# A change to a kernel

A Trainium2 kernel in Tile. Each change is traced through the code before it is run; then its result is given, and at the end why.

## The inputs

From the reference program:

~~~python
D_MODEL = 1024
BATCH = 1
SEQ = 256
DEPTH = 2
N_HEADS = 16
HEAD_DIM = D_MODEL // N_HEADS
ROPE_DIM = HEAD_DIM // 4
ROPE_THETA = 500000.0
ATTN_SCALE = HEAD_DIM ** -0.5
DILATED_PAIRS = ((128, 1), (512, 4), (2048, 16))
N_DIL = len(DILATED_PAIRS)
BAND_BLOCK = 128
MOBA_BLOCK = 256
MOBA_TOPK = 3
MOBA_QCHUNK = 128
D_FF = 2816
CONV_WIDTH = 3
RMS_EPS = 1e-6
N_LAYERS_A = (DEPTH + 1) // 2
N_LAYERS_B = DEPTH // 2
kernel_name = "hybrid_dilated_moba_convffn"
_drawn_inputs = setup_inputs
def setup_inputs(seed: int = 0) -> dict:
    key = jax.random.key(seed)
    ks = jax.random.split(key, 16)
    hd_all = N_HEADS * HEAD_DIM
    def w(k, shape, fan_in):
        return jax.random.normal(k, shape, jnp.float32) * fan_in ** -0.5
    def gain(k, shape):
        return 1.0 + 0.1 * jax.random.normal(k, shape, jnp.float32)
    return {
        'x': jax.random.normal(ks[0], (BATCH, SEQ, D_MODEL), jnp.float32),
        'attn_norm': gain(ks[1], (DEPTH, D_MODEL)),
        'a_w_qkv': w(ks[2], (N_LAYERS_A, D_MODEL, 3 * N_DIL * hd_all), D_MODEL),
        'a_q_norm': gain(ks[3], (N_LAYERS_A, N_DIL, HEAD_DIM)),
        'a_k_norm': gain(ks[4], (N_LAYERS_A, N_DIL, HEAD_DIM)),
        'a_w_o': w(ks[5], (N_LAYERS_A, hd_all, D_MODEL), hd_all),
        'b_w_qkv': w(ks[6], (N_LAYERS_B, D_MODEL, 3 * hd_all), D_MODEL),
        'b_q_norm': gain(ks[7], (N_LAYERS_B, HEAD_DIM)),
        'b_k_norm': gain(ks[8], (N_LAYERS_B, HEAD_DIM)),
        'b_w_o': w(ks[9], (N_LAYERS_B, hd_all, D_MODEL), hd_all),
        'ffn_norm': gain(ks[10], (DEPTH, D_MODEL)),
        'ffn_w_up': w(ks[11], (DEPTH, D_MODEL, 2 * D_FF), D_MODEL),
        'ffn_conv_w': w(ks[12], (DEPTH, CONV_WIDTH, 2 * D_FF), CONV_WIDTH),
        'ffn_conv_b': 0.01 * jax.random.normal(ks[13], (DEPTH, 2 * D_FF), jnp.float32),
        'ffn_w_down': w(ks[14], (DEPTH, D_FF, D_MODEL), D_FF),
    }
def setup_inputs(seed=0):
    import zlib
    import numpy as np
    out = dict(_drawn_inputs(seed))
    spreads = {}
    factors = {'a_q_norm': 2.836,
     'a_k_norm': 2.823,
     'b_q_norm': 3.488,
     'b_k_norm': 3.897,
     'ffn_conv_b': 5.261}
    for name, (base, spread) in spreads.items():
        noise = np.random.default_rng([zlib.crc32(name.encode()), seed]).standard_normal(out[name].shape)
        drawn = base * np.exp(spread * noise) if base else spread * noise
        out[name] = __import__('jax').numpy.asarray(drawn.astype(out[name].dtype))
    for name, factor in factors.items():
        out[name] = (out[name] * factor).astype(out[name].dtype)
    return out
~~~

## The kernel

This version passes the check below.

~~~python
from contextlib import ExitStack
import numpy as np
import concourse.bass as bass
import concourse.tile as tile
from concourse import mybir
from concourse.masks import make_identity
from concourse._compat import with_exitstack
F32 = mybir.dt.float32
F32R = mybir.dt.float32r
I32 = mybir.dt.int32
AF = mybir.ActivationFunctionType
ALU = mybir.AluOpType
AX = mybir.AxisListType
P = 128
D = 1024
S = 256
NH = 16
HD = 64
NG = 3
DFF = 2816
NFB = DFF // P
PK = 8 + 128 + 128 + 2 * 8 * NFB
EPS = 1e-6
HS = 4
SW = HS * HD
NSEC = NH // HS
NEG = -1.0e30
PAIRS = ((128, 1), (512, 4), (2048, 16))
RAW, WB, QB, TB, AHEAD = 4, 8, 5, 6, 5
WARM = 4
SPARE = {152 + 3 * i + 2 for i in range(6)}
OUT_UNITS = ((0, 0), (0, 1), (1, 0), (1, 1), (0, 2), (1, 2), (0, 3), (1, 3))
OUT_ORDER = (((1, 0, 0, 1), (1, 1, 0, 1), (2, 0, 2, 3), (0, 1, 2), (1, 0, 4, 5), (0, 0, 6), (0, 0, 7), (0, 1, 3), (1, 1, 4),
              (1, 1, 5), (0, 1, 6), (0, 1, 7)),
             tuple((1, 0, u) for u in range(8)) + tuple((int(u < 6), 1, u) for u in range(8)))
def r32(ap):
    return ap.bitcast(F32)
class Stream:
    def __init__(self, nc, pool, srcs, spare):
        self.nc, self.pool, self.srcs, self.spare = nc, pool, srcs, spare
        self.raw, self.parts = [], []
        self.taken = self.free = self.done = 0
        self.gone = set()
    def load(self, n=RAW):
        while len(self.raw) < min(len(self.srcs), self.done + n):
            src = self.srcs[len(self.raw)]
            t = self.pool.tile(list(src.shape), F32, name="raw", bufs=RAW)
            if len(src.shape) > 3 and src.shape[2] > 1:
                for i in range(src.shape[1]):
                    self.nc.sync.dma_start(t[:, i], src[:, i])
            else:
                self.nc.sync.dma_start(t, src)
            self.raw.append(t)
    def start(self, n=1):
        for _ in range(n):
            if len(self.parts) < min(len(self.srcs), self.free + WB):
                raw = self.raw[len(self.parts)]
                hi = self.pool.tile(list(raw.shape), F32R, name="whi", bufs=WB)
                lo = self.pool.tile(list(raw.shape), F32R, name="wlo", bufs=WB)
                self.nc.scalar.activation(hi, raw, AF.Copy)
                self.parts.append((hi, lo))
    def finish(self, n=WB):
        while self.done < len(self.parts) and n > 0:
            n -= 1
            hi, lo = self.parts[self.done]
            e = self.nc.gpsimd if self.done in self.spare else self.nc.vector
            e.tensor_sub(lo, self.raw[self.done], r32(hi))
            self.done += 1
            self.load()
    def pump(self, n=1):
        self.start(n)
        self.finish()
    def take(self, n):
        while len(self.parts) < self.taken + n:
            k = len(self.parts)
            self.pump()
            assert len(self.parts) > k
        self.taken += n
        return [(i, *self.parts[i]) for i in range(self.taken - n, self.taken)]
    def release(self, *units):
        self.gone.update(u[0] for u in units)
        while self.free in self.gone:
            self.free += 1
@with_exitstack
def trunk_kernel(ctx, tc, x, a_w_qkv, a_w_o, b_w_qkv, b_w_o, ffn_norm, ffn_w_up, ffn_w_down, gains, pack, mask_a, mask_b,
                 out):
    nc = tc.nc
    cp = ctx.enter_context(tc.tile_pool(name="cp", bufs=1))
    wp = ctx.enter_context(tc.tile_pool(name="wp", bufs=1))
    bp = ctx.enter_context(tc.tile_pool(name="bp", bufs=1))
    sp = ctx.enter_context(tc.tile_pool(name="sp", bufs=1))
    ps = ctx.enter_context(tc.tile_pool(name="ps", bufs=1, space=bass.MemoryType.PSUM))
    ctx.enter_context(tc.manual_schedule())
    def qkv_cols(w, k0, nk, c0, n, stride):
        row = w.shape[1]
        return bass.AP(tensor=w.tensor, offset=w.offset + k0 * P * row + c0,
                       ap=[[row, P], [P * row, nk], [stride, n], [1, SW]])
    def qkv_units(w, ng):
        h3 = ng * NH * HD
        for sec in range(NSEC):
            for g in range(ng):
                c0 = g * NH * HD + sec * SW
                yield from (qkv_cols(w, 2 * u, 2, c0, 2, h3) for u in range(4))
            c0 = 2 * h3 + sec * SW
            if ng == 3:
                yield from (qkv_cols(w, 2 * u, 2, c0, 2, NH * HD) for u in range(4))
                c0 += 2 * NH * HD
            yield from (qkv_cols(w, 4 * u, 4, c0, 1, SW) for u in range(2))
    def out_units(w):
        wv = w.rearrange("(k p) n -> p k n", p=P)
        for n, u in OUT_UNITS:
            yield wv[:, 2 * u:2 * u + 2, n * 512:(n + 1) * 512]
    NPAIR = NFB // 2
    NT = 3
    DOWNS = {f: (2 * f - 4, 2 * f - 3) for f in range(2, NPAIR - NT + 2)}
    def ffn_units(l):
        wu = ffn_w_up[l].rearrange("(k p) n -> p k n", p=P)
        wd = ffn_w_down[l].rearrange("(b p) n -> p b n", p=P)
        for f in range(NPAIR):
            for j in range(2):
                c0 = j * DFF + f * 2 * P
                yield from (wu[:, 4 * h:4 * h + 4, c0:c0 + 2 * P] for h in range(2))
            yield from (wd[:, b, :] for b in DOWNS.get(f, ()))
        for b in range(NFB - 2 * NT, NFB):
            yield wd[:, b, :]
    ws = Stream(nc, wp, [u for l, (q, ng, o) in enumerate(((a_w_qkv[0], NG, a_w_o[0]), (b_w_qkv[0], 1, b_w_o[0])))
                         for it in (qkv_units(q, ng), out_units(o), ffn_units(l)) for u in it], SPARE)
    now = [0]
    first, pre, mid, post = {}, {}, {}, {}
    def at(table, dt, fn, *args):
        table.setdefault(now[0] + dt, []).append((fn, args))
    def turn(fn, pump=2):
        t = now[0]
        ws.start(min(pump, 1 if len(ws.parts) - ws.taken >= AHEAD else 2))
        for f, a in first.pop(t, ()):
            f(*a)
        ws.finish(1)
        for f, a in pre.pop(t, ()):
            f(*a)
        ws.finish()
        if fn is not None:
            fn()
        for f, a in post.pop(t, ()):
            f(*a)
        now[0] += 1
    xr = cp.tile([P, 2, D], F32, name="xr")
    def gain_row(l):
        g = cp.tile([P, D], F32, name="gain", bufs=1)
        nc.gpsimd.dma_start(g, ffn_norm[l:l + 1, :].to_broadcast([P, D]))
        return g
    def load_classes(c, h):
        cols = slice(h * 512, (h + 1) * 512)
        for a in range(2):
            nc.sync.dma_start(xr[a * 64:(a + 1) * 64, c, cols],
                              x[0].rearrange("(i a c) d -> a c i d", a=2, c=2)[a, c, :, cols])
    gn = cp.tile([P, 2, 8], F32, name="gn")
    load_classes(0, 0)
    nc.gpsimd.dma_start(gn, gains.rearrange("p (l k) -> p l k", l=2))
    ident = cp.tile([P, P], F32, name="ident")
    make_identity(nc, ident)
    ws.load(2)
    load_classes(0, 1)
    ws.load(4)
    for h in range(2):
        load_classes(1, h)
    pk = cp.tile([P, PK], F32, name="pk")
    nc.gpsimd.dma_start(pk, pack)
    mA = cp.tile([P, 768], F32, name="mA")
    nc.gpsimd.dma_start(mA, mask_a)
    mB = cp.tile([P, 384], F32, name="mB")
    nc.gpsimd.dma_start(mB, mask_b)
    gcol = pk[:, 0:8].rearrange("p (j g) -> p j g", j=2)
    tabs = [pk[:, 8 + 64 * l:72 + 64 * l].rearrange("p (c j d) -> p c j d", c=2, j=2) for l in range(2)]
    gbf = pk[:, 136:264].rearrange("p (m d) -> p m d", d=16)
    cwT = [pk[:, 264 + l * 176:440 + l * 176] for l in range(2)]
    CG = cp.tile([P, 2, 4, 2, 16], F32, name="CG")
    SG = cp.tile([P, 2, 4, 2, 16], F32, name="SG")
    for tab, m0, m1 in ((tabs[0], 0, 6), (tabs[1], 6, 8)):
        for c in range(2):
            n = m1 - m0
            g = gbf[:, m0:m1]
            o = CG[:, c].rearrange("p g j d -> p (g j) d")[:, m0:m1]
            nc.gpsimd.tensor_mul(o, tab[:, c, 0:1, :].to_broadcast([P, n, 16]), g)
            o = SG[:, c].rearrange("p g j d -> p (g j) d")[:, m0:m1]
            nc.gpsimd.tensor_mul(o[:, :, 0:8], tab[:, c, 1:2, 0:8].to_broadcast([P, n, 8]), g[:, :, 8:16])
            nc.gpsimd.tensor_mul(o[:, :, 8:16], tab[:, c, 1:2, 8:16].to_broadcast([P, n, 8]), g[:, :, 0:8])
    gqk = cp.tile([P, 4], F32, name="gqk")
    nc.gpsimd.tensor_mul(gqk, gcol[:, 0, :], gcol[:, 1, :])
    nc.gpsimd.memset(gqk[0:16, :], 1.0)
    nc.gpsimd.memset(gqk[64:80, :], 1.0)
    MAGIC = 1597463007.0
    def rsqrt_pool(ssq, scale, keep=None):
        e = nc.gpsimd
        n = ssq.shape[-1]
        def new(name, dt=F32):
            return sp.tile([P, 2 * HS], dt, name=name, bufs=2)[:, 0:n]
        v = new("rs_v")
        e.tensor_scalar(v, ssq, scale, EPS, op0=ALU.mult, op1=ALU.add)
        yi = new("rs_y", I32)
        e.tensor_scalar(yi, v.bitcast(I32), -0.5, MAGIC, op0=ALU.mult, op1=ALU.add)
        y = yi.bitcast(F32)
        for cubic in (True, False):
            t, s = new("rs_t"), new("rs_s")
            y2 = new("rs_y2") if cubic or keep is None else keep
            e.tensor_mul(t, y, y)
            e.tensor_mul(t, t, v)
            if cubic:
                e.tensor_scalar(s, t, 0.375, -1.25, op0=ALU.mult, op1=ALU.add)
                e.tensor_mul(s, s, t)
                e.tensor_scalar(s, s, 1.875, None, op0=ALU.add)
            else:
                e.tensor_scalar(s, t, -0.5, 1.5, op0=ALU.mult, op1=ALU.add)
            e.tensor_mul(y2, s, y)
            y = y2
        return y
    def rsqrt_rows(acc, scale):
        w = sp.tile([P, 4], F32, name="rn_v", bufs=2)
        nc.vector.tensor_scalar(w[:, 0:1], acc[:, 0:1], 64 * scale, 64 * EPS, op0=ALU.mult, op1=ALU.add)
        nc.vector.scalar_tensor_tensor(w[:, 1:2], acc[:, 1:2], 64 * scale, w[:, 0:1], op0=ALU.mult, op1=ALU.add)
        yi = sp.tile([P, 1], I32, name="rn_i", bufs=2)
        nc.vector.tensor_scalar(yi, w[:, 1:2].bitcast(I32), -0.5, MAGIC - 2.0 ** 31, op0=ALU.mult, op1=ALU.add)
        nc.vector.tensor_scalar_mul(w[:, 2:3], w[:, 1:2], 0.25)
        nc.vector.tensor_scalar_mul(w[:, 3:4], w[:, 1:2], 0.0625)
        y = yi.bitcast(F32)
        for i in range(3):
            t = sp.tile([P, 1], F32, name="rn_t", bufs=2)
            nc.vector.scalar_tensor_tensor(t, y, w[:, i + 1:i + 2], y, op0=ALU.mult, op1=ALU.mult)
            y2 = sp.tile([P, 1], F32, name="rn_y" if i < 2 else "rn_r", bufs=2 if i < 2 else 4)
            nc.vector.scalar_tensor_tensor(y2, t, -3.0, y, op0=ALU.add, op1=ALU.mult)
            y = y2
        return y
    class Norm:
        def __init__(self, dst, c):
            self.dst, self.c = dst, c
            self.acc = sp.tile([P, 2], F32, name="nacc", bufs=2)
        def square(self, h):
            junk = sp.tile([P, 512], F32, name="sq", bufs=2)
            nc.scalar.activation(junk, xr[:, self.c, h * 512:(h + 1) * 512], AF.Square,
                                 accum_out=self.acc[:, h:h + 1])
        def flip(self, src, name="acc", bufs=3):
            t = ps.tile([P, 512], F32, name=name, bufs=bufs)
            for k in range(4):
                nc.tensor.transpose(t[:, k * P:(k + 1) * P], src[:, k * P:(k + 1) * P], ident)
            return t
    class FullNorm(Norm):
        def __init__(self, dst, c, gain):
            super().__init__(dst, c)
            self.gain = gain
        def scale(self):
            r = rsqrt_rows(self.acc, 1.0 / D)
            self.xn = []
            for h in range(2):
                xn = bp.tile([P, 512], F32, name="qk", bufs=4)
                sl = slice(h * 512, (h + 1) * 512)
                nc.vector.scalar_tensor_tensor(xn, xr[:, self.c, sl], r, self.gain[:, sl], op0=ALU.mult, op1=ALU.mult)
                self.xn.append(xn)
        def transpose(self, h):
            split_T(self.dst, h * 4, 4, self.c, self.flip(self.xn[h]))
    class LateNorm(Norm):
        def __init__(self, dst, c, gain):
            super().__init__(dst, c)
            self.gain = gain
        def scale(self, pool=False):
            if pool:
                s = sp.tile([P, 1], F32, name="rn_s", bufs=2)
                nc.gpsimd.tensor_add(s, self.acc[:, 0:1], self.acc[:, 1:2])
                self.r = rsqrt_pool(s, 1.0 / D, sp.tile([P, 1], F32, name="rn_r", bufs=4))
            else:
                self.r = rsqrt_rows(self.acc, 1.0 / D)
        def transpose(self, h):
            t = self.flip(xr[:, self.c, h * 512:(h + 1) * 512], ("S", "PT")[self.c], 2)
            xg = bp.tile([P, 512], F32, name="qk", bufs=4)
            g = self.gain[:, h * 4:h * 4 + 4, None].to_broadcast([P, 4, P])
            nc.vector.tensor_mul(xg.rearrange("p (k t) -> p k t", k=4), t.rearrange("p (k t) -> p k t", k=4), g)
            split_T(self.dst, h * 4, 4, self.c, xg)
    def split_T(dst, k0, nk, c, src_ps, spread=False):
        if spread:
            d = dst[:, k0:k0 + nk].rearrange("p k j (i a c) -> p j c k a i", a=2, c=2)[:, :, c]
            hi, lo = d[:, 0], d[:, 1]
            s = src_ps[:, 0:nk * P].rearrange("p (k a i) -> p k a i", a=2, i=64)
        else:
            cs = slice(c * P, (c + 1) * P)
            hi, lo = dst[:, k0:k0 + nk, 0, cs], dst[:, k0:k0 + nk, 1, cs]
            s = src_ps[:, 0:nk * P].rearrange("p (k t) -> p k t", t=P)
        nc.scalar.activation(hi, s, AF.Copy)
        nc.vector.tensor_sub(lo, s, r32(hi))
    def new_T():
        return cp.tile([P, 8, 2, S], F32R, name="xT", bufs=2)
    def new_acc():
        return ps.tile([P, 512], F32, name="acc", bufs=3)
    def mm3(acc, T, k, c, hi, lo, first, last):
        cs = slice(c * P, (c + 1) * P)
        nc.tensor.matmul(acc, T[:, k, 0, cs], hi, start=first, stop=False)
        nc.tensor.matmul(acc, T[:, k, 1, cs], hi, start=False, stop=False)
        nc.tensor.matmul(acc, T[:, k, 0, cs], lo, start=False, stop=last)
    def attention(xT, norms, ng, g0, mask):
        dil = ng == 3
        moff = 3 * P if dil else P
        aT = new_T()
        def product(n, done):
            nk = 4 // n
            nu = 8 // nk
            box = {}
            def part(c, u):
                def go():
                    if c == 0:
                        box[u] = ws.take(2)
                    if u == 0:
                        box["acc"] = new_acc()
                    for i, (_, hi, lo) in enumerate(box[u]):
                        if i == 1:
                            for f, a in mid.pop(now[0], ()):
                                f(*a)
                        for kk in range(nk):
                            k = (u + i) * nk + kk
                            mm3(box["acc"][:, 0:n * SW], xT, k, c, hi[:, kk].rearrange("p j n -> p (j n)"),
                                lo[:, kk].rearrange("p j n -> p (j n)"), k == 0, k == 7)
                    if c == 1:
                        ws.release(*box[u])
                    if u + 2 == nu:
                        done(c, box["acc"])
                return go
            for c in range(2):
                for u in range(0, nu, 2):
                    yield part(c, u)
        def qk_block(g, res):
            res.append(None)
            def done(c, acc):
                qk = bp.tile([P, 512], F32, name="qk", bufs=4)
                nc.scalar.activation(qk, acc, AF.Copy, scale=norms[c].r)
                sq = sp.tile([P, 512], F32, name="sq", bufs=2)
                nc.scalar.activation(sq, acc, AF.Square, scale=norms[c].r)
                at(first, 1, head_sums, c, qk, sq)
            def head_sums(c, qk, sq):
                ssq = sp.tile([P, 8], F32, name="qssq", bufs=2)
                nc.vector.tensor_reduce(ssq, sq.rearrange("p (h d) -> p h d", d=HD), axis=AX.X, op=ALU.add)
                at(pre, 1, rotate, c, qk, rsqrt_pool(ssq, 1.0 / HD))
            def rotate(c, qk, rs):
                t3 = qk.rearrange("p (h d) -> p h d", d=HD)
                nc.vector.tensor_mul(t3, t3, rs[:, :, None].to_broadcast([P, 8, HD]))
                t4 = qk.rearrange("p (j h d) -> p j h d", j=2, d=HD)
                ra = sp.tile([P, 2, HS, 16], F32, name="ra", bufs=1)
                rb = sp.tile([P, 2, HS, 16], F32, name="rb", bufs=1)
                cg = CG[:, c, g0 + g]
                sg = SG[:, c, g0 + g]
                nc.vector.tensor_mul(ra, t4[:, :, :, 0:16], cg[:, :, None, :].to_broadcast([P, 2, HS, 16]))
                for lo_, hi_ in ((0, 8), (8, 0)):
                    nc.vector.tensor_mul(rb[:, :, :, lo_:lo_ + 8], t4[:, :, :, hi_:hi_ + 8],
                                         sg[:, :, None, lo_:lo_ + 8].to_broadcast([P, 2, HS, 8]))
                nc.vector.tensor_add(t4[:, :, :, 0:16], ra, rb)
                at(post, 1, transpose, c, qk)
            def transpose(c, qk):
                if c == 0:
                    if dil and g > 0:
                        res[g] = [bp.tile([P, 2, 2, P], F32R, name="t0", bufs=TB) for _ in range(2)]
                    elif dil:
                        res[g] = [bp.tile([P, 2, 2, S], F32R, name="kT", bufs=QB) for _ in range(2)]
                    else:
                        res[g] = (bp.tile([P, 2, 2, P], F32R, name="t0", bufs=TB),
                                  bp.tile([P, 2, 2, P], F32R, name="t0", bufs=TB),
                                  bp.tile([P, 2, 2, S], F32R, name="kT", bufs=QB))
                tp = new_acc()
                for i in range(4):
                    nc.tensor.transpose(tp[:, i * P:(i + 1) * P], qk[:, i * P:(i + 1) * P], ident)
                q = tp[:, 0:2 * P].rearrange("p (r t) -> p r t", r=2)
                k = tp[:, 2 * P:4 * P].rearrange("p (r t) -> p r t", r=2)
                gk = gqk[:, g0 + g:g0 + g + 1]
                cs = slice(c * P, (c + 1) * P)
                copies, subs = [], []
                def plain(t0):
                    copies.extend(((r32(t0[:, 0]), q, 1.0), (r32(t0[:, 1]), k, gk)))
                def split(hi, lo, src, scale):
                    copies.append((hi, src, 1.0 if scale is None else scale))
                    subs.append((hi, lo, src, scale))
                if dil and g > 0:
                    plain(res[g][c])
                elif dil:
                    qT, kT = res[g]
                    split(kT[:, :, 0, cs], kT[:, :, 1, cs], k, gk)
                    split(qT[:, :, 0, cs], qT[:, :, 1, cs], q, None)
                else:
                    t0, q1, kT = res[g]
                    split(kT[:, :, 0, cs], kT[:, :, 1, cs], k, gk)
                    if c == 0:
                        plain(t0)
                    else:
                        split(q1[:, 0], q1[:, 1], q, None)
                for o, src, scale in copies:
                    nc.scalar.activation(o, src, AF.Copy, scale=scale)
                at(first, 1, second_parts, subs)
            def second_parts(subs):
                for hi, lo, src, scale in subs:
                    if scale is None:
                        nc.vector.tensor_sub(lo, src, r32(hi))
                    else:
                        nc.vector.scalar_tensor_tensor(lo, src, scale, r32(hi), op0=ALU.mult, op1=ALU.subtract)
            yield from product(2, done)
        def v_block(n, res):
            def done(c, acc):
                rt = norms[c].r
                if n == 2 or not dil:
                    res[c] = [bp.tile([P, SW], F32, name="v1", bufs=4)]
                    nc.scalar.activation(res[c][0], acc[:, 0:SW], AF.Copy, scale=rt)
                if n == 2:
                    t = bp.tile([P, 2, SW], F32, name="v2", bufs=3)
                    res[c].append(t)
                    for a in range(2):
                        r = slice(a * 64, (a + 1) * 64)
                        nc.scalar.activation(t[r, a], acc[r, SW:2 * SW], AF.Copy, scale=rt[r])
                elif dil:
                    t = res[c][1]
                    for a in range(2):
                        r = slice(a * 64, (a + 1) * 64)
                        nc.scalar.activation(t[64 - a * 64:128 - a * 64, a], acc[r, 0:SW], AF.Copy, scale=rt[r])
            yield from product(n, done)
        O = {}
        def step_A(sec, c, heads, qkT, v):
            S2 = [ps.tile([P, 512], F32, name="S", bufs=2) for _ in range(2)]
            n = 3 * P if dil else (c + 1) * P
            cs = slice(c * P, (c + 1) * P)
            parts = ((0, 0), (1, 0), (0, 1))
            for i in range(0, len(heads), 2):
                two = [(S2[h % 2], i // 2 * n, slice(h % 2 * HD, h % 2 * HD + HD), h // 2) for h in heads[i:i + 2]]
                if not dil and c == 0:
                    t0 = qkT[0][0]
                    for s2, o, rows, pr in two:
                        nc.tensor.matmul(s2[:, o:o + n], r32(t0[rows, 0, pr]), r32(t0[rows, 1, pr]),
                                         start=True, stop=True)
                    continue
                for a, b in parts:
                    for s2, o, rows, pr in two:
                        q = qkT[0][0][rows, pr, a, cs] if dil else qkT[0][1][rows, a, pr]
                        k = qkT[0][-1][rows, pr, b]
                        nc.tensor.matmul(s2[:, o:o + S], q, k, start=(a + b == 0), stop=(b == 1))
                if dil:
                    for a in range(2):
                        r = slice(a * 64, (a + 1) * 64)
                        for j in range(2):
                            t = qkT[1 + (a + j) % 2][c]
                            for s2, o, rows, pr in two:
                                oj = o + S + j * 64
                                nc.tensor.matmul(s2[r, oj:oj + 64], r32(t[rows, 0, pr, r]), r32(t[rows, 1, pr, r]),
                                                 start=True, stop=True)
            at(first, 1, step_E, sec, c, heads, v, S2, n)
        def step_E(sec, c, heads, v, S2, n):
            den = sp.tile([P, 4], F32, name="den", bufs=2)
            sm = bp.tile([P, 768], F32, name="sm", bufs=2)
            mx = sp.tile([P, 4], F32, name="mx", bufs=2)
            nb_ = sp.tile([P, 4], F32, name="nbias", bufs=2)
            for i, h in enumerate(heads):
                sl = slice(i * n, (i + 1) * n)
                o = i // 2 * n
                nc.vector.tensor_tensor_reduce(
                    out=sm[:, sl], in0=S2[h % 2][:, o:o + n], in1=mask[:, c * moff:c * moff + n], op0=ALU.add,
                    op1=ALU.max, scale=1.0, scalar=-3.0e38, accum_out=mx[:, i:i + 1])
                nc.vector.tensor_scalar_mul(nb_[:, i:i + 1], mx[:, i:i + 1], -(HD ** -0.5))
                nc.scalar.activation(sm[:, sl], sm[:, sl], AF.Exp, bias=nb_[:, i:i + 1], scale=HD ** -0.5,
                                     accum_out=den[:, i:i + 1])
            at(first, 1, step_R, heads, sm, den, n)
            at(post, 1 if dil or sec < NSEC - 1 else 2, step_T, sec, c, heads, v, sm, n)
        def step_R(heads, sm, den, n):
            rd = sp.tile([P, 4], F32, name="rd", bufs=2)
            nc.vector.reciprocal(rd[:, 0:len(heads)], den[:, 0:len(heads)])
            for i in range(len(heads)):
                sl = slice(i * n, (i + 1) * n)
                nc.vector.tensor_scalar(sm[:, sl], sm[:, sl], rd[:, i:i + 1], None, op0=ALU.mult)
        def step_T(sec, c, heads, v, sm, n):
            tot = n * len(heads)
            Tp = [ps.tile([P, 512], F32, name="PT", bufs=2) for _ in range((tot + 511) // 512)]
            for b in range(tot // P):
                o = b % 4 * P
                nc.tensor.transpose(Tp[b // 4][:, o:o + P], sm[:, b * P:(b + 1) * P], ident)
            at(pre, 1, step_V, sec, c, heads, v, Tp, tot)
        def step_V(sec, c, heads, v, Tp, tot):
            pT = bp.tile([P, 768], F32, name="pT", bufs=2)
            for i, t in enumerate(Tp):
                w = min(512, tot - i * 512)
                nc.scalar.activation(pT[:, i * 512:i * 512 + w], t[:, 0:w], AF.Copy)
            at(post, 1, step_C, sec, c, heads, v, pT)
        def step_C(sec, c, heads, v, pT):
            if heads[0] == 0:
                O[sec, c] = ps.tile([P, 512], F32, name="O", bufs=1)
            nblk = 3 if dil else c + 1
            for i in range(0, len(heads), 2):
                blocks = [(b, slice(0, P), v[b][0]) for b in range(2 if dil else nblk)]
                if dil:
                    blocks[1:1] = [(2, slice(a * 64, a * 64 + 64), v[c][1][:, a]) for a in range(2)]
                for n, (b, q, vb) in enumerate(blocks):
                    for j, h in enumerate(heads[i:i + 2]):
                        o, p = h // 2 * P, ((i + j) * nblk + b) * P
                        nc.tensor.matmul(O[sec, c][j * HD:(j + 1) * HD, o + q.start:o + q.stop],
                                         vb[:, h * HD:(h + 1) * HD], pT[:, p + q.start:p + q.stop],
                                         start=(n == 0), stop=(n == len(blocks) - 1))
            if heads[-1] == HS - 1:
                at(first, 1, split_T, aT, sec * 2, 2, c, O[sec, c], dil)
        if dil:
            plan = [(13, 0, (0, 1)), (17, 0, (2, 3)), (22, 1, (0, 1)), (26, 1, (2, 3))]
            last = [(13, 0, (0, 1)), (14, 0, (2, 3)), (15, 1, (0, 1)), (16, 1, (2, 3))]
        else:
            plan = [(5, 0, (0, 1, 2, 3)), (7, 1, (0, 1)), (9, 1, (2, 3))]
            last = [(5, 0, (0, 1, 2, 3)), (9, 1, (0, 1)), (11, 1, (2, 3))]
        pumps = (0, 0) + 8 * (1,) if dil else (2, 0, 0, 2, 1, 2)
        for sec in range(NSEC):
            qk, v = [], [None, None]
            for s, c, heads in (plan if sec < NSEC - 1 else last):
                at(post, s + (1 if sec == 0 and ng == 1 and c == 1 else 0), step_A, sec, c, heads, qk, v)
            gens = [qk_block(g, qk) for g in range(ng)] + ([v_block(2, v)] if ng == 3 else []) + [v_block(1, v)]
            fns = [fn for gen in gens for fn in gen]
            lead = []
            if sec == 0:
                lead = fns[0:2] + (fns[4:5] if ng == 1 else [])
                fns = lead + fns[2:4] + fns[len(lead) + 2:]
            for i, fn in enumerate(fns):
                turn(fn, pumps[i] if sec == 0 and i < len(pumps) else 2)
        return aT
    def out_proj(l, aT, dst):
        gain = gain_row(l)
        acc, units = {}, {}
        norms = [FullNorm(dst, c, gain) for c in range(2)]
        def piece(c, *idx):
            def go():
                for n, u in idx:
                    if c == 0:
                        units[n, u] = ws.take(1)[0]
                    _, hi, lo = units[n, u]
                    if u == 0:
                        acc[c, n] = ps.tile([P, 512], F32, name="acc" if c == 0 else "S", bufs=3 - c)
                    for kk in range(2):
                        k = 2 * u + kk
                        mm3(acc[c, n], aT, k, c, hi[:, kk], lo[:, kk], k == 0, k == 7)
                    if c == 1:
                        ws.release(units[n, u])
                    if u == 3:
                        sl = xr[:, c, n * 512:(n + 1) * 512]
                        nc.vector.tensor_add(sl, acc[c, n], sl)
                        norms[c].square(n)
                        if n == 1:
                            norms[c].scale()
                            if c == 0:
                                at(post, 3, norms[c].transpose, 0)
                                at(post, 3, norms[c].transpose, 1)
            return go
        for pump, c, *us in OUT_ORDER[l]:
            turn(piece(c, *(OUT_UNITS[u] for u in us)), pump)
        at(mid, 1, norms[1].transpose, 0)
        at(post, 1, norms[1].transpose, 1)
    def ffn(xT, l, end):
        cw = cwT[l]
        dacc = []
        acts, dw = {}, {}
        st0 = [{"acc": ps.tile([P, 512], F32, name="PT", bufs=2)} for _ in range(2)]
        box = {}
        def first_up(c, j):
            def go():
                if c == 0:
                    box[j] = ws.take(2)
                if j == 0:
                    box["acc"] = new_acc()
                acc = box["acc"]
                for k in range(8):
                    if k == 4:
                        for f, a in mid.pop(now[0], ()):
                            f(*a)
                    _, hi, lo = box[j][k // 4]
                    mm3(acc[:, j * S:(j + 1) * S], xT, k, c, hi[:, k % 4], lo[:, k % 4], k == 0, k == 7)
                if c == 1:
                    ws.release(*box[j])
                if j == 1:
                    u = bp.tile([P, 512], F32, name="qk", bufs=4)
                    nc.scalar.activation(u, acc, AF.Copy)
                    at(post, 1, flip, c, u)
            return go
        def flip(c, u):
            for j in range(2):
                for e in range(2):
                    o = e * S + c * P
                    nc.tensor.transpose(st0[j]["acc"][:, o:o + P], u[:, j * S + e * P:j * S + e * P + P], ident)
            if c == 1:
                for j in range(2):
                    st0[j]["t"] = bp.tile([P, 512], F32, name="qk", bufs=4)
                    at(pre, 1 + 2 * j, conv, 0, j, st0[j])
        def up(f, j, e, st):
            def go():
                if e == 0:
                    st["u"], st["acc"] = ws.take(2), new_acc()
                    st["t"] = bp.tile([P, 512], F32, name="qk", bufs=4)
                o = st["acc"][:, e * S:(e + 1) * S]
                for k in range(8):
                    _, hi, lo = st["u"][k // 4]
                    es = slice(e * P, (e + 1) * P)
                    nc.tensor.matmul(o, hi[:, k % 4, es], xT[:, k, 0], start=(k == 0), stop=False)
                    nc.tensor.matmul(o, hi[:, k % 4, es], xT[:, k, 1], start=False, stop=False)
                    nc.tensor.matmul(o, lo[:, k % 4, es], xT[:, k, 0], start=False, stop=(k == 7))
                if e == 1:
                    ws.release(*st["u"])
                    at(first if f == NPAIR - 1 and j else pre, 1, conv, f, j, st)
            return go
        def conv(f, j, st):
            t = st["t"]
            us = [st["acc"][:, e * S:(e + 1) * S] for e in range(2)]
            ts = [t[:, e * S:(e + 1) * S] for e in range(2)]
            bs = [j * NFB + 2 * f + e for e in range(2)]
            for u, o, b in zip(us, ts, bs):
                nc.scalar.activation(o, u, AF.Identity, bias=cw[:, 132 + b:133 + b], scale=cw[:, 88 + b:89 + b])
            for d, first_tap in ((1, 44), (2, 0)):
                for u, o, b in zip(us, ts, bs):
                    nc.vector.scalar_tensor_tensor(o[:, d:S], u[:, 0:S - d], cw[:, first_tap + b:first_tap + b + 1],
                                                   o[:, d:S], op0=ALU.mult, op1=ALU.add)
            if j == 0:
                nc.scalar.activation(st["t"], st["t"], AF.Silu)
                acts[f] = st["t"]
            else:
                g = acts[f]
                nc.vector.tensor_mul(g, g, st["t"])
                ah = bp.tile([P, 2, 512], F32R, name="kT", bufs=QB)
                nc.scalar.activation(ah[:, 0], g, AF.Copy)
                nc.vector.tensor_sub(ah[:, 1], g, r32(ah[:, 0]))
                acts[f] = ah
        def down(b, c, ns=(0, 1)):
            f, e = divmod(b, 2)
            cs = slice(e * S + c * P, e * S + (c + 1) * P)
            if not dacc:
                dacc.extend([ps.tile([P, 512], F32, name=t, bufs=2) for _ in range(2)] for t in ("S", "PT"))
            if b not in dw:
                dw[b] = ws.take(1)[0]
            _, hi, lo = dw[b]
            for n in ns:
                o = dacc[c][n]
                sl = slice(n * 512, (n + 1) * 512)
                nc.tensor.matmul(o, acts[f][:, 0, cs], hi[:, sl], start=(b == 0), stop=False)
                nc.tensor.matmul(o, acts[f][:, 1, cs], hi[:, sl], start=False, stop=False)
                nc.tensor.matmul(o, acts[f][:, 0, cs], lo[:, sl], start=False, stop=(b == NFB - 1))
            if c == 1 and ns[-1] == 1:
                ws.release(dw[b])
        def downs(b):
            def go():
                for c in range(2):
                    down(b, c)
            return go
        for c in range(2):
            for j in range(2):
                turn(first_up(c, j), 2 * c)
        for f in range(1, NPAIR):
            for j in range(2):
                st = {}
                for e in range(2):
                    turn(up(f, j, e, st), 1 if f == 1 and (j, e) != (1, 0) else 2)
                    if j == 1 and f in DOWNS:
                        turn(downs(DOWNS[f][e]))
        rest = list(range(NFB - 2 * NT, NFB))
        def tail(c, bs, ns):
            def go():
                for b in bs:
                    down(b, c, ns)
                if bs[-1] == NFB - 1:
                    for n in ns:
                        sl = slice(n * 512, (n + 1) * 512)
                        nc.vector.tensor_add(xr[:, c, sl], dacc[c][n], xr[:, c, sl])
                        end(c, n)
            return go
        for pump, c, b, *ns in ((1, 0, 0, 0, 1), (1, 0, 2, 0, 1), (0, 1, 0, 0, 1), (2, 0, 4, 0), (1, 0, 4, 1),
                                (0, 1, 2, 0, 1), (0, 1, 4, 0), (0, 1, 4, 1)):
            turn(tail(c, rest[b:b + 2], ns), pump)
    xT = new_T()
    norms = [LateNorm(xT, c, gn[:, 0]) for c in range(2)]
    def ready(n):
        for h in range(2):
            n.transpose(h)
    def start(n):
        for h in range(2):
            n.square(h)
        n.scale(n.c == 0)
    warm = ps.tile([P, 512], F32, name="PT", bufs=2)
    nc.scalar.activation(sp.tile([P, 512], F32, name="sq", bufs=2)[:, 0:P], ident, AF.Copy)
    for i in range(WARM):
        nc.tensor.matmul(warm[:, 0:P], ident, ident, start=True, stop=True)
    ws.start(1)
    norms[0].transpose(0)
    for i in range(WARM):
        nc.tensor.matmul(warm[:, 0:P], ident, ident, start=True, stop=True)
    ws.pump(1)
    def chunk0():
        norms[0].transpose(1)
        ws.pump(2)
        start(norms[0])
    at(mid, 0, chunk0)
    at(mid, 1, norms[1].transpose, 0)
    at(mid, 1, ws.start)
    at(mid, 1, norms[1].transpose, 1)
    at(mid, 1, ws.finish)
    at(pre, 2, start, norms[1])
    aT = attention(xT, norms, NG, 0, mA)
    for c in range(2):
        nc.gpsimd.dma_start(xr[:, c, :], x[0, c * P:(c + 1) * P, :])
    xT = new_T()
    out_proj(0, aT, xT)
    xT2 = new_T()
    norms2 = [LateNorm(xT2, c, gn[:, 1]) for c in range(2)]
    def end0(c, n):
        norms2[c].square(n)
        if n == 1:
            norms2[c].scale(True)
            if c == 0:
                at(post, 1, ready, norms2[0])
    ffn(xT, 0, end0)
    at(pre, 2, ready, norms2[1])
    aT = attention(xT2, norms2, 1, 3, mB)
    xT = new_T()
    out_proj(1, aT, xT)
    def end1(c, n):
        sl = slice(n * 512, (n + 1) * 512)
        nc.sync.dma_start(out[0, c * P:(c + 1) * P, sl], xr[:, c, sl])
    ffn(xT, 1, end1)
_INS = ["x", "a_w_qkv", "a_w_o", "b_w_qkv", "b_w_o", "ffn_norm", "ffn_w_up", "ffn_w_down"]
def _gains(norm):
    return norm.reshape(-1, P).T
def _rope():
    f = np.float32
    inv = f(500000.0) ** (-np.arange(0, 16, 2, dtype=f) / f(16))
    ang = np.arange(S, dtype=f)[:, None] * inv.astype(f)[None, :]
    cos, sin = np.cos(ang).astype(f), np.sin(ang).astype(f)
    return np.stack([np.concatenate([cos, cos], 1), np.concatenate([-sin, sin], 1)], 1)
def _pack(a_q_norm, a_k_norm, b_q_norm, b_k_norm, ffn_conv_w, ffn_conv_b):
    g = np.stack([np.concatenate([a_q_norm[0], b_q_norm]), np.concatenate([a_k_norm[0], b_k_norm])])
    col = np.tile(g.transpose(2, 0, 1).reshape(HD, 8), (2, 1))
    rope = _rope().reshape(S, 32)
    tab = [r.reshape(2, P, 32).transpose(1, 0, 2).reshape(P, 64) for r in (rope[_classes()], rope)]
    rows = np.broadcast_to(g[:, :, 0:16].transpose(1, 0, 2).reshape(1, 128), (P, 128))
    taps = np.concatenate([ffn_conv_w, ffn_conv_b[:, None]], 1).reshape(2, 4 * 2 * NFB, P)
    return np.concatenate([col, *tab, rows, taps[0].T, taps[1].T], 1)
def _classes():
    return np.concatenate([np.arange(r, S, 4) for r in (0, 2, 1, 3)])
def _constants():
    f = np.float32
    t = np.arange(S)[:, None]
    s = np.arange(S)[None, :]
    d = t - s
    ms = [np.where((d >= 0) & (d % dil == 0) & (d <= w), f(0), f(NEG)).astype(f) for w, dil in PAIRS]
    o = _classes()
    mask_a = []
    for c in range(2):
        q = o[c * P:(c + 1) * P]
        mask_a.append(ms[0][q][:, o])
        A, B = q[:64], q[64:]
        mask_a.append(np.block([[ms[1][A][:, A], ms[2][A][:, A]], [ms[2][B][:, B], ms[1][B][:, B]]]))
    mask_a = np.concatenate(mask_a, 1)
    caus = np.where(d >= 0, f(0), f(NEG)).astype(f)
    mask_b = np.concatenate([caus[:P, :P], caus[P:, :]], 1)
    return {"mask_a": mask_a, "mask_b": mask_b}
def kernel(**inputs):
    import concourse.bacc as _bacc
    from concourse.bass_utils import run_bass_kernel_spmd as _run
    nc = _bacc.Bacc("TRN2", target_bir_lowering=False, num_devices=1)
    arrays, args = {}, []
    inputs = {k: np.asarray(v) for k, v in inputs.items()}
    small = ("a_q_norm", "a_k_norm", "b_q_norm", "b_k_norm", "ffn_conv_w", "ffn_conv_b")
    more = {"gains": _gains(inputs["attn_norm"]), "pack": _pack(*(inputs[k] for k in small)), **_constants()}
    for name in _INS + list(more):
        a = np.ascontiguousarray(more[name] if name in more else inputs[name])
        arrays[f"in_{name}_dram"] = a
        args.append(nc.dram_tensor(f"in_{name}_dram", a.shape, mybir.dt.from_np(a.dtype), kind="ExternalInput").ap())
    args.append(nc.dram_tensor("out_0_dram", (1, S, D), F32, kind="ExternalOutput").ap())
    with tile.TileContext(nc) as tc:
        trunk_kernel(tc, *args)
    r = _run(nc, [arrays], core_ids=[0])
    return r.results[0]["out_0_dram"]
~~~

## The check

Each version is built for the chip and then run in the instruction-level simulator with its race detector on. The run must end, and the outputs must be finite and agree with the reference within bounds. A version can fail by a data race, a semaphore race, a deadlock, NaN or inf, wrong values, a read of memory that it has not written, or a refusal by the build. The simulator fills memory that was never written with NaN and refuses most reads of bytes that still belong to an earlier tile. Tile gives a tile its slot at its first write; tiles of one tag take their slots in the order in which the code first writes them, while other ready work may be reordered; a deadlock over slots is found when the kernel is built.

## Change 1, to the kernel above

~~~diff
--- before.py
+++ after.py
@@ -83,7 +83,7 @@
             self.free += 1
 @with_exitstack
 def trunk_kernel(ctx, tc, x, a_w_qkv, a_w_o, b_w_qkv, b_w_o, ffn_norm, ffn_w_up, ffn_w_down, gains, pack, mask_a, mask_b,
-                 out):
+                 x_t, out):
     nc = tc.nc
     cp = ctx.enter_context(tc.tile_pool(name="cp", bufs=1))
     wp = ctx.enter_context(tc.tile_pool(name="wp", bufs=1))
@@ -148,21 +148,26 @@
         g = cp.tile([P, D], F32, name="gain", bufs=1)
         nc.gpsimd.dma_start(g, ffn_norm[l:l + 1, :].to_broadcast([P, D]))
         return g
-    def load_classes(c, h):
-        cols = slice(h * 512, (h + 1) * 512)
+    def load_classes(c):
         for a in range(2):
-            nc.sync.dma_start(xr[a * 64:(a + 1) * 64, c, cols],
-                              x[0].rearrange("(i a c) d -> a c i d", a=2, c=2)[a, c, :, cols])
+            nc.sync.dma_start(xr[a * 64:(a + 1) * 64, c, :], x[0].rearrange("(i a c) d -> a c i d", a=2, c=2)[a, c])
+    def load_T(c, h):
+        t = bp.tile([P, 512], F32, name="qk", bufs=4)
+        nc.sync.dma_start(t, x_t[:, c, h * 512:(h + 1) * 512])
+        x_T[c, h] = t
+    x_T = {}
     gn = cp.tile([P, 2, 8], F32, name="gn")
-    load_classes(0, 0)
     nc.gpsimd.dma_start(gn, gains.rearrange("p (l k) -> p l k", l=2))
+    load_T(0, 0)
     ident = cp.tile([P, P], F32, name="ident")
     make_identity(nc, ident)
     ws.load(2)
-    load_classes(0, 1)
+    load_T(0, 1)
+    load_classes(0)
     ws.load(4)
     for h in range(2):
-        load_classes(1, h)
+        load_T(1, h)
+    load_classes(1)
     pk = cp.tile([P, PK], F32, name="pk")
     nc.gpsimd.dma_start(pk, pack)
     mA = cp.tile([P, 768], F32, name="mA")
@@ -268,7 +273,8 @@
             else:
                 self.r = rsqrt_rows(self.acc, 1.0 / D)
         def transpose(self, h):
-            t = self.flip(xr[:, self.c, h * 512:(h + 1) * 512], ("S", "PT")[self.c], 2)
+            self.take(h, self.flip(xr[:, self.c, h * 512:(h + 1) * 512], ("S", "PT")[self.c], 2))
+        def take(self, h, t):
             xg = bp.tile([P, 512], F32, name="qk", bufs=4)
             g = self.gain[:, h * 4:h * 4 + 4, None].to_broadcast([P, 4, P])
             nc.vector.tensor_mul(xg.rearrange("p (k t) -> p k t", k=4), t.rearrange("p (k t) -> p k t", k=4), g)
@@ -674,19 +680,17 @@
     nc.scalar.activation(sp.tile([P, 512], F32, name="sq", bufs=2)[:, 0:P], ident, AF.Copy)
     for i in range(WARM):
         nc.tensor.matmul(warm[:, 0:P], ident, ident, start=True, stop=True)
+    norms[0].take(0, x_T[0, 0])
     ws.start(1)
-    norms[0].transpose(0)
-    for i in range(WARM):
-        nc.tensor.matmul(warm[:, 0:P], ident, ident, start=True, stop=True)
     ws.pump(1)
     def chunk0():
-        norms[0].transpose(1)
+        norms[0].take(1, x_T[0, 1])
         ws.pump(2)
         start(norms[0])
     at(mid, 0, chunk0)
-    at(mid, 1, norms[1].transpose, 0)
+    at(mid, 1, norms[1].take, 0, x_T[1, 0])
     at(mid, 1, ws.start)
-    at(mid, 1, norms[1].transpose, 1)
+    at(mid, 1, norms[1].take, 1, x_T[1, 1])
     at(mid, 1, ws.finish)
     at(pre, 2, start, norms[1])
     aT = attention(xT, norms, NG, 0, mA)
@@ -712,6 +716,8 @@
         nc.sync.dma_start(out[0, c * P:(c + 1) * P, sl], xr[:, c, sl])
     ffn(xT, 1, end1)
 _INS = ["x", "a_w_qkv", "a_w_o", "b_w_qkv", "b_w_o", "ffn_norm", "ffn_w_up", "ffn_w_down"]
+def _transposed(x):
+    return x[0][_classes()].reshape(2, P, 8, P).transpose(3, 0, 2, 1).reshape(P, 2, 8 * P)
 def _gains(norm):
     return norm.reshape(-1, P).T
 def _rope():
@@ -754,7 +760,7 @@
     arrays, args = {}, []
     inputs = {k: np.asarray(v) for k, v in inputs.items()}
     small = ("a_q_norm", "a_k_norm", "b_q_norm", "b_k_norm", "ffn_conv_w", "ffn_conv_b")
-    more = {"gains": _gains(inputs["attn_norm"]), "pack": _pack(*(inputs[k] for k in small)), **_constants()}
+    more = {"gains": _gains(inputs["attn_norm"]), "pack": _pack(*(inputs[k] for k in small)), **_constants(), "x_t": _transposed(inputs["x"])}
     for name in _INS + list(more):
         a = np.ascontiguousarray(more[name] if name in more else inputs[name])
         arrays[f"in_{name}_dram"] = a
~~~

### Trace

1. Hunks in order.
   - The signature gains `x_t` before `out`.
   - `load_classes` loses its column half and now moves 1024 columns per DMA into `xr`. `load_T` is new: a tile of tag "qk" in `bp` (bufs=4), written by a sync DMA and kept in the dict `x_T`. The calls are reordered.
   - `LateNorm.transpose` is split: `take(h, t)` holds the gain multiply and `split_T`.
   - The start-up drops one transpose and a second group of WARM matmuls. `chunk0` and the two `mid` entries call `take` with `x_T` tiles instead of transposing `xr`.
   - `_transposed` and the "x_t" entry of `more` are new.

2. Argument order. `args` follows `_INS` (8 names) and then `more`: gains, pack, mask_a, mask_b, x_t; `out` is appended last. The signature reads `gains, pack, mask_a, mask_b, x_t, out`. The positions agree.

3. Host layout. `x[0][_classes()]` is (256, 1024). `reshape(2, P, 8, P)` gives [c, t, k, p], and `transpose(3, 0, 2, 1)` gives [p, c, k, t], reshaped to (128, 2, 1024). Element [p, c, k*128+t] is x[class row c*128+t, column k*128+p]. The old path transposed `xr[:, c, h*512+k*128 ...]` into `t[:, k*P:(k+1)*P]`, which is column k*128+p on partition p and token t along the free axis. For h=0 the slice is k=0..3, for h=1 it is k=4..7. The gain index `h * 4:h * 4 + 4` matches. The values agree.

4. `load_classes(c)`. The source `[a, c]` after the rearrange is [64, 1024], and the destination is `xr[a*64:(a+1)*64, c, :]`, also [64, 1024]. `xr` is still complete for `start(norms[c])`, which squares 512-column halves, and RAW tracking orders those squares behind the DMAs. Nothing is lost.

5. Engine legality of the new multiply. `nc.vector.tensor_mul(xg..., t..., g)` formerly read `t` from PSUM and now reads it from SBUF. All operands start at partition 0, so the two SBUF inputs share a quadrant. It is legal.

6. Who holds slots of tag "qk"? `load_T` makes `bp.tile([P, 512], F32, name="qk", bufs=4)`. The other users of the name are `xg` in `take`, `xn` in `FullNorm.scale`, `qk` in `qk_block`, and the ffn tiles, all with bufs=4. At start-up no "qk" tile precedes the `load_T` calls. In code order:
   - `load_T(0, 0)`: first write by the DMA, slot 0.
   - `load_T(0, 1)`: slot 1.
   - `load_T(1, 0)`: slot 2.
   - `load_T(1, 1)`: slot 3.
   
   After these calls all four slots are taken, before any reader of the four tiles is issued.

7. Next "qk" tile. The first `take` in code order is `norms[0].take(0, x_T[0, 0])`, after the warm matmuls. It runs `xg = bp.tile([P, 512], F32, name="qk", bufs=4)`, and the first write of `xg` is `nc.vector.tensor_mul(xg..., t..., g)`, where `t` is `x_T[0, 0]`. This is the fifth tile of the tag. Question: can a slot be free at that write?
   - Slot 0 holds `x_T[0, 0]`. Its only reader is this same tensor_mul, so its release follows that instruction.
   - Slot 1 holds `x_T[0, 1]`, read by `take(1, x_T[0, 1])` in `chunk0`, a `mid` entry of turn 0, issued later. That read also writes a later "qk" tile, the sixth, which comes after `xg` in the tag's order.
   - Slots 2 and 3 hold `x_T[1, 0]` and `x_T[1, 1]`, read in the `mid` entries of turn 1, again by multiplies that write the seventh and eighth tiles of the tag.

   No slot is released before the multiply starts. The multiply needs a slot to write `xg`, and each release needs either this multiply or one that writes a later tile of the same tag.

8. Can reordering break that? Tiles of one tag are first written in code order, so the sixth tile cannot be placed before the fifth. Even out of order, each of the four multiplies needs its own output slot while reading an input in one of the four held slots. None of them can be the first to run. Could `xg` share slot 0 with its own input? A release depends on all accessors of the old tile, and the multiply is one of them, so the new tile would wait for the instruction that first writes it. That is a self-cycle.

9. Comparison with the old code: there `t` lived in PSUM under tags "S" and "PT" with bufs=2, so `xg` was the first "qk" tile and had four free slots. With the loads moved into "qk", the count goes from 0 held to 4 held at the first `xg`. If only three loads had come first, a slot would have been left; four loads fill the ring exactly.

10. Remaining places. Removing the transposes takes away only PSUM tiles of "S"/"PT"; the `warm` tile keeps its first group of WARM matmuls, and `flip` is still used by `ready` for `norms2`. `ws.start(1)` and `ws.pump(1)` keep their order with two units loaded and then four. `norms[1].take` in `mid` of turn 1 evaluates `x_T[1, 0]` after the dict is filled. SBUF use does not grow: `bp`'s "qk" tag keeps four slots of 2 KiB each. None of these fails earlier.

11. Weighing. The layout, argument order and legality checks close. The slot cycle in tag "qk" is certain on every schedule and is met at the first `take`, when the build places tiles. The forecast is a deadlock over slots: `xg` waits for `x_T[0, 0]`'s slot, whose only reader is the instruction that writes `xg`.

Verdict before the run: it deadlocks (chance of passing: 3 in 100).

### Result

The version deadlocked.

~~~text
DeadlockException: Deadlock detected!
Tile qk_138 (needed by I-139, InstTensorTensor from kernel.py::280) is waiting for a slot of tag 'qk' (without tag= or offset=, a tile's tag is its name) of pool 'bp' (bufs=4); all of that tag's slots are held by qk_100, qk_75, qk_88, qk_98.
Tile raw_149 (needed by I-150, InstDMACopy from kernel.py::50) is waiting for a slot of tag 'raw' (without tag= or offset=, a tile's tag is its name) of pool 'wp' (bufs=4); all of that tag's slots are held by raw_82, raw_85, raw_92, raw_95.
If the tiles on a line above must be live at the same time, raise bufs= for their tag or give some of them another tag.
  line 769, in kernel: with tile.TileContext(nc) as tc:
~~~

## Trying a fix

Step 7 found it: `qk_138` is the fifth tile, `xg`, written by I-139; `qk_75`, `qk_88`, `qk_98` and `qk_100` are the four loads. `raw_149` likely waits behind that cycle. The loads need slots outside "qk"; "t0", idle at start-up, has six of equal size.

~~~diff
--- before.py
+++ after.py
@@ -153,5 +153,5 @@
             nc.sync.dma_start(xr[a * 64:(a + 1) * 64, c, :], x[0].rearrange("(i a c) d -> a c i d", a=2, c=2)[a, c])
     def load_T(c, h):
-        t = bp.tile([P, 512], F32, name="qk", bufs=4)
+        t = bp.tile([P, 512], F32, name="t0", bufs=TB)
         nc.sync.dma_start(t, x_t[:, c, h * 512:(h + 1) * 512])
         x_T[c, h] = t
~~~

The four loads take four of the six "t0" slots, and the four `xg` tiles again find "qk" empty. Each load is released by its multiply in `take`, all issued by turn 1, before `transpose` in `qk_block` asks for "t0". Both shapes hold 2 KiB per partition, so SBUF does not grow; a separate four-slot tag would add 8 KiB to a nearly full memory. The remaining risk is mixing F32 and F32R in one tag, or a fault hidden so far. Chance of passing: 90 in 100.

The patched version passed the check.

The run shows that the version passes with the four loads outside "qk", and that F32 loads and F32R tiles can share "t0" in this check; the patched version was not run on a chip. The patch cures the fault: the cycle is gone, the preload stays. The sentence that the loads need slots outside "qk" is too strong: the message also offers a larger `bufs=`, and a fifth "qk" slot would leave one for the first `xg`, though that was not run. The loads borrow four "t0" slots only until their multiplies, and the other two are enough for the first two "t0" tiles of `qk_block`. "sm" and "pT", two larger slots each, are also idle then.

## Why change 1 failed

The deciding rules are that a tile takes its slot at its first write, and that a slot is released only after all accessors of its tile. An instruction that reads a tile therefore cannot take that tile's slot for another tile whose first write it is.

In the passing kernel the same multiply read `t` from PSUM tags "S" and "PT", so it held no slot of its output's tag.

On a chip. The build stops while the instructions are being ordered, so no program exists and nothing reaches a chip.

The trace in hindsight. Steps 6 to 8 decided it, and the result confirms them.

Step 10 has a slip: "`norms[1].take` in `mid` of turn 1 evaluates `x_T[1, 0]`". The argument is evaluated where `at(mid, 1, norms[1].take, 0, x_T[1, 0])` is called, before turn 0; the dict is filled by then as well, so the conclusion stands.

The trace did not foresee the waiting `raw` tile. The pass of the patched version, which keeps the layout, the argument order, `load_classes` and the multiply's SBUF input, supports steps 2 to 5.

To carry over. When a change preloads tiles into a tag that their consumer also allocates from, count the slots held at the consumer's first write, and check that a slot is still free there or that at least one holder's last access can run without waiting for that write and is not that write itself.
